# A change to a kernel

A Trainium2 kernel in raw Bass. Each change is traced through the code before it is run; then its result is given, and at the end why.

## The inputs

From the reference program:

~~~python
D_MODEL = 1024
BATCH = 1
SEQ = 512
DEPTH = 2
N_META = 16
D_MIX = D_MODEL
D_CONV = D_MIX // 2
CONV_WIDTH = 31
N_HEADS = 8
HEAD_DIM = 64
D_ATTN = N_HEADS * HEAD_DIM
N_IDX_HEADS = 8
IDX_DIM = 64
TOPK_MAX = 256
ROPE_THETA = 10000.0
Q_BLOCK = 64
POS_BLOCK = 128
LN_EPS = 1e-5
IDX_SCALE = IDX_DIM ** -0.5
IDX_W_SCALE = N_IDX_HEADS ** -0.5
DEEPNORM_ALPHA = (2.0 * DEPTH) ** 0.25
DEEPNORM_BETA = (8.0 * DEPTH) ** -0.25
IN_SIZES = [D_CONV, D_CONV, D_CONV, D_ATTN, D_ATTN, D_ATTN, D_ATTN,
            N_IDX_HEADS * IDX_DIM, IDX_DIM, N_IDX_HEADS]
D_IN = sum(IN_SIZES)
IN_SPLITS = [sum(IN_SIZES[:i + 1]) for i in range(len(IN_SIZES) - 1)]
DEPTH_2 = 1
GRID_W = 64
N_Q_HEADS = 8
N_KV_HEADS = 2
GQA_GROUP = N_Q_HEADS // N_KV_HEADS
ATTN_WIDTH = N_Q_HEADS * HEAD_DIM
KV_WIDTH = N_KV_HEADS * HEAD_DIM
Q_BLOCK_2 = 128
AXIAL_DIM = HEAD_DIM // 2
CHUNK = 128
N_GROUPS = 8
GMLP_WIDTH = 512
GROUP_DIM = GMLP_WIDTH // N_GROUPS
N_BRANCHES = 2
EPS = 1e-6
def setup_inputs(seed=0):
    out = dict(first_inputs(seed))
    for name, value in second_inputs(seed + 1).items():
        if name != "x":
            out[name + "_2"] = value
    return out
def setup_inputs(seed=0):
    import zlib
    import numpy as np
    out = dict(_drawn_inputs(seed))
    spreads = {}
    factors = {'conv_b': 8.0,
     'conv_ln_g': 8.0,
     'conv_ln_b': 8.0,
     'post_ln_g': 3.804,
     'post_ln_b': 3.414,
     'q_gain_2': 22.035,
     'k_gain_2': 8.0,
     'ln_v_gain_2': 23.06,
     'ln_v_bias_2': 57.509,
     'b_spatial_2': 22.08,
     'b_merge_2': 8.0}
    for name, (base, spread) in spreads.items():
        noise = np.random.default_rng([zlib.crc32(name.encode()), seed]).standard_normal(out[name].shape)
        drawn = base * np.exp(spread * noise) if base else spread * noise
        out[name] = __import__('jax').numpy.asarray(drawn.astype(out[name].dtype))
    for name, factor in factors.items():
        out[name] = (out[name] * factor).astype(out[name].dtype)
    return out
~~~

## The kernel

This version passes the check below. Parts that the changes do not touch are left out, as marked.

~~~python
from contextlib import ExitStack
import numpy as np
import concourse.bass as bass
from concourse import mybir
ALU = mybir.AluOpType
ACT = mybir.ActivationFunctionType
F32 = mybir.dt.float32
F32R = mybir.dt.float32r
BF16 = mybir.dt.bfloat16
P = 128
D = 1024
KD = D // P
SEQ = 512
META = 16
L = META + SEQ
PAD = 30
TAP_COUNT = PAD + 1
DC = 512
CT = DC // P
HEADS = 8
HD = 64
# ... lines 22 to 28 left out
IDX_W_SCALE = HEADS ** -0.5
# ... lines 30 to 33 left out
GD = DC // GROUPS
START = [0, 16, 144, 272, 400]
SIZE = [16, 128, 128, 128, 128]
END = [s + n for s, n in zip(START, SIZE)]
# ... lines 38 to 54 left out
def weight_stream():
# ... lines 56 to 90 left out
    for l in range(DEPTH):
        conv_input(l, 0)
        pairs(l, "qi")
        blocks.append(((l, "ki", 0), KD * (HD + HEADS), (l, "ki", 0)))
# ... lines 95 to 108 left out
    for c in range(0, 2 * KD, 2):
        blocks.append(((l, "gm", c), BLOCK, (l, "gm", c + 1)))
        uses.extend([(l, "gm", c), (l, "gm", c + 1)])
# ... lines 112 to 132 left out
def attention_items(l):
    return [(t, hd) for t in query_tiles(l) for hd in range(HEADS)]
# ... lines 135 to 170 left out
def attention_extras(l):
    tiles = list(query_tiles(l))
    n = len(attention_items(l))
    todo = {engine: [[] for _ in range(n)] for engine in ("pe", "act", "dve_middle", "dve", "pool")}
    for i, gate in enumerate(GATES_AHEAD):
        todo["dve"][i].append(gate)
    for i, gate in GATES_AT[l]:
        todo["pe"][i].append(gate)
        todo["act"][i].append(gate)
        todo["dve"][i + 1].append(gate)
    for i, first in enumerate(range(TAPS_AHEAD, len(TAPS), TAPS_PER_ITEM)):
        todo["dve"][i].append(("taps", first, first + TAPS_PER_ITEM))
    for t, i, forth, back in CONV_AT[l]:
        todo["pe"][i].append(("fwd", t, forth))
        todo["dve"][i + 1].append(("stats", t))
        todo["pool"][i + 1].append(("deviation", "conv", t))
        todo["dve"][i + 2].append(("norm", t))
        todo["pe"][i + 3].append(("back", t, back))
        todo["act"][i + 3].append(("affine", t))
        todo["dve"][i + 5].append(("y", "conv", t))
        todo["act"][i + 5].append(("hi", "conv", t))
        todo["pool"][i + 5].append(("lo", "conv", t))
    for j, t in enumerate(tiles[:-1]):
        i = (j + 1) * HEADS + 1
        todo["dve_middle"][i].append(("y", "attn", t))
        todo["act"][i].append(("hi", "attn", t))
        todo["pool"][i + 1].append(("lo", "attn", t))
    for i, key in SPLITS_AT[l]:
        for half in range(2):
            todo["act"][i + half].append(("split", NUMBER[(l, *key)], half))
        todo["pool"][i + 1].append(("weights", NUMBER[(l, *key)]))
    for i, part, t, buf in OUTPUT_AT[l]:
        todo["pe"][i].append(("wo", part, t, buf))
        todo["dve"][i + 1].append(("residual", part, t))
    for t, i in POST_AT[l]:
        todo["dve"][i].append(("aggregate", t))
        todo["pool"][i].append(("deviation", "post", t))
        todo["dve"][i + 1].append(("post", t))
        if l == DEPTH - 1:
            todo["act"][i + 1].append(("square", t))
            todo["pool"][i + 1].append(("input", t))
    todo["pe"][OUTPUT_CONV_AT[l]].append(("wo conv", 0))
    return todo
# ... lines 214 to 220 left out
        self.sem = sem
        self.counted = counted
        self.steps = {}
    def mark(self, step):
        assert step not in self.steps, step
        self.steps[step] = len(self.steps) + 1
        return self.sem
    def at(self, step):
        if self.counted is None:
            return 1
        return self.counted[step]
def build(nc, io, counted):
    with ExitStack() as ctx:
# ... lines 234 to 265 left out
        widx = sb("w_idx", [P, 4, HEADS])
# ... lines 267 to 302 left out
        SC_AT = where[0]
        score = sb("score", [P, SCORES])
        pt = [sb(f"probs_t{i}", [P, 640], at=SC_AT + 2560 * i) for i in range(2)]
# ... lines 306 to 318 left out
        v2 = sb("v2", [P, 4, 2 * HD])
        k2_hi = sb("k2_hi", [P, 2, SEQ], F32R)
        TABLES_AT = where[0]
# ... lines 322 to 334 left out
        pt2 = [sb(f"probs2_t{i}", [P, SEQ], at=TABLES_AT + 2048 * (1 + i)) for i in range(2)]
# ... lines 336 to 374 left out
        psum_full = signal("psum_full")
        act_took = signal("act_took")
# ... lines 377 to 402 left out
        def taken(use):
            if use[1] in ("O", "O2"):
                return y_made.sem, y_made.at((use[0], "attn", use[2]))
            by = dve_took if use[1] in TAKEN_BY_DVE else act_took
# ... lines 407 to 409 left out
        items2 = [(t, hd) for t in range(4) for hd in range(HEADS)]
        block = ctx.enter_context(nc.Block())
        @block.sync
        def _(sp):
            def load_weights(n):
                key, width, _ = BLOCKS[n]
                if n >= RING:
                    sp.wait_ge(psum_full.sem, psum_full.at(BLOCKS[n - RING][2]))
# ... lines 418 to 424 left out
            def load_post_ln(l):
                sp.wait_ge(psum_full.sem, psum_full.at((l, "fwd", 4)))
                sp.dma_start(ln_g[:, :], row(io["post_ln_g"][l], D)).then_inc(ln_loaded, 16)
                sp.dma_start(ln_b[:, :], row(io["post_ln_b"][l], D)).then_inc(ln_loaded, 16)
            def load_block2():
                sp.wait_ge(psum_full.sem, psum_full.at((DEPTH - 1, "fwd", 4)))
                for dst, src in (
# ... lines 432 to 434 left out
                ):
                    sp.dma_start(dst, src).then_inc(block2_loaded, 16)
                sp.dma_start(gain[:, :], row(io["norm_gain_2"][0], D)).then_inc(gain_loaded, 16)
            def load_mix():
                sp.wait_ge(normed.sem, normed.at((DEPTH - 1, "h", 4)))
                for dst, src in (
# ... lines 441 to 443 left out
                ):
                    sp.dma_start(dst, src).then_inc(mix_loaded, 16)
# ... lines 446 to 450 left out
            for dst, src in ((vec[:, :], io["vectors"]), (cos[:, :], io["rope_cos"]),
                             (sin[:, :], io["rope_sin"]), (ident[:, :], io["identity"])):
                sp.dma_start(dst, src).then_inc(consts_loaded, 16)
            for n in range(2, len(BLOCKS)):
                key = BLOCKS[n][0]
                if key == (0, "v", 0):
                    sp.dma_start(h[0:META, 0, :], io["meta_tokens"]).then_inc(h_loaded, 16)
# ... lines 458 to 471 left out
        def _(act):
# ... lines 473 to 486 left out
            def full(use):
                act.wait_ge(psum_full.sem, psum_full.at(use))
# ... lines 489 to 503 left out
            def take_channels(l, name, c):
                use = (l, name, c)
                first = META if l and name in ("q", "qi") else 0
                ps, _ = halves(use, first)
                if name == "a":
                    if l == 1:
                        act.wait_ge(tap_done.sem, tap_done.at((0, c, TAP_COUNT - 1)))
                    act.activation(pair(u[:, c, PAD:PAD + L]), ps, ACT.Copy, scale=0.5).then_inc(act_took.mark(use), 1)
                elif name == "g":
                    buf = shift_buffer(use)
                    act.activation(pair(buf[:, :]), ps, ACT.Tanh, scale=0.5).then_inc(act_took.mark(use), 1)
                else:
# ... lines 516 to 518 left out
                    if name == "q" and c == 0:
                        act.wait_ge(score_added.sem, score_added.at((l, HEADS - 1, 1)))
# ... lines 521 to 525 left out
                    got.then_inc(act_took.mark(use), 1)
                if (name, c) not in BESIDE_INDEX:
                    next_blocks(use)
            def take_index_keys(l):
# ... lines 530 to 532 left out
                if l == 1:
                    act.wait_ge(psum_full.sem, psum_full.at((0, "idx", HEADS - 1, 4)))
                act.activation(pair(ki[0:HD, :]), ps[0:HD], ACT.Copy)
                act.activation(pair(wit[HD:HD + HEADS, :]), ps[HD:HD + HEADS], ACT.Copy)
# ... lines 537 to 539 left out
                got.then_inc(act_took.mark(use), 1)
                next_blocks(use)
            def index_weights(l):
                use = (l, "wT", 0)
                ps = full(use)
                act.activation(widx[:, :, :], ps[:, 0, 0:4 * HEADS].rearrange("p (t x) -> p t x", t=4),
                               ACT.Copy, scale=IDX_W_SCALE).then_inc(act_took.mark(use), 1)
            def index_relu(l, first):
                for t, hd in [(t, first + odd) for t in INDEX_ORDER for odd in range(2)]:
# ... lines 549 to 553 left out
                    if END[t] <= 512:
                        src, dst = ps[:, 0, 0:END[t]], relu[n % 8][:, 0:END[t]]
                    else:
                        src, dst = ps[:, 0:2, 0:END[t] // 2], pair(relu[n % 8][:, 0:END[t]])
                    act.activation(dst, src, ACT.Relu, scale=IDX_SCALE).then_inc(act_took.mark(use), 1)
            def gate_tanh(l, name, c, half):
                use = (l, name, c, half)
                a, b = column_halves(META if l else 0)[half]
# ... lines 562 to 565 left out
            def take_v(l, t):
                use = (l, "v", t)
                ps = full(use)
                act.activation(v[0:SIZE[t], t, :], ps[0:SIZE[t], 0, :], ACT.Copy).then_inc(act_took.mark(use), 1)
# ... lines 570 to 577 left out
            def take_probs_t(l, i):
                t, hd = items[l][i]
                n = SIZE[t]
                use = (l, "PT", t, hd)
                act.wait_ge(psum_full.sem, psum_full.at(use))
                dst = pt[i % 2]
                if t == 0:
                    act.activation(dst[0:META, 0:n], bank["A"][0:META, 0, 0:n], ACT.Copy).then_inc(act_took.mark(use), 1)
                elif t < 4:
                    act.activation(dst[:, 0:t * P + n], bank["A"][:, 0, 0:t * P + n], ACT.Copy) \
                        .then_inc(act_took.mark(use), 1)
                else:
                    act.activation(dst[:, 0:t * P], bank["A"][:, 0, 0:t * P], ACT.Copy)
                    act.activation(dst[0:META, SEQ:SEQ + n], bank["B"][0:META, 1, 0:n], ACT.Copy) \
                        .then_inc(act_took.mark(use), 1)
# ... lines 593 to 598 left out
            def conv_affine(l, t):
# ... lines 600 to 608 left out
                got.then_inc(act_took.mark(use), 1)
                act.wait_ge(act_took.sem, act_took.at(use))
# ... lines 611 to 643 left out
            for l in range(DEPTH):
# ... lines 645 to 670 left out
                todo = extras[l]["act"]
                n = len(items[l])
                exps(l, 0)
                for i in range(n):
# ... lines 675 to 677 left out
                    for op in todo[i]:
# ... lines 679 to 706 left out
            def take_rows(name, t):
                use = (2, name, t)
                ps = full(use)
                if name == "q":
                    act.activation(qrow[t][:, 0:8, :], ps[:, 0, :].rearrange("p (h d) -> p h d", d=HD), ACT.Copy) \
                        .then_inc(act_took.mark(use), 1)
                elif name == "kv":
                    act.activation(qrow[t][:, 8:10, :], ps[:, 0, 0:P].rearrange("p (h d) -> p h d", d=HD), ACT.Copy)
                    act.activation(v2[:, t, :], ps[:, 0, P:2 * P], ACT.Copy).then_inc(act_took.mark(use), 1)
                elif name == "vin":
                    act.activation(vv[:, t, :], ps[:, 0, :], ACT.Gelu_apprx_tanh).then_inc(act_took.mark(use), 1)
                elif name == "u":
                    act.activation(ug[:, t, :], ps[:, 0, :], ACT.Gelu_apprx_tanh).then_inc(act_took.mark(use), 1)
                else:
                    act.activation(sgb[t][:, :], ps[:, 0, :], ACT.Silu).then_inc(act_took.mark(use), 1)
                next_blocks(use)
            def take_gates(name, c):
                use = (2, name, c)
                ps = full(use)
                if name == "ga":
                    act.activation(sga[:, c, :], ps[:, 0, :], ACT.Silu).then_inc(act_took.mark(use), 1)
                else:
                    if c == 0:
                        act.wait_ge(normed.sem, normed.at((2, "ug", 3)))
                    act.activation(tg[:, c, :], ps[:, 0, :], ACT.Tanh, scale=0.5, bias=bmerge[:, c:c + 1]) \
                        .then_inc(act_took.mark(use), 1)
            def take_qk_t(t):
# ... lines 734 to 737 left out
                for odd in range(2):
                    part = slice(HD * odd, HD * odd + HD)
                    act.activation(q2[t // 2][part, :, t % 2, odd, :],
                                   ps[part, 0, :].rearrange("p (c n) -> p c n", n=P), ACT.Copy)
                for g in range(2):
                    for s in range(2):
                        got = act.activation(k2_hi[HD * s:HD * s + HD, g, P * t:P * t + P],
                                             ps[HD * g:HD * g + HD, 1, 0:P], ACT.Copy)
                got.then_inc(hi_made.mark(use), 1)
            def exps2(i):
                t, hd = items2[i]
                use = (2, "S2", t, hd)
                act.wait_ge(rsum_made.sem, rsum_made.at((2, "max", i)))
                act.activation(e2[i % 3][:, :], psum(use)[:, 0, :], ACT.Exp, bias=nmax[:, i % 4:i % 4 + 1],
                               accum_out=psums[:, i % 4:i % 4 + 1]).then_inc(act_took.mark(use), 1)
            def take_probs2_t(i):
                t, hd = items2[i]
# ... lines 755 to 761 stand in the diff
                if part == "gm":
                    ps = full((2, "gmT", t))
                    act.activation(mlp_hi[:, :, c0:c1], ps[:, 0, :].rearrange("p (c n) -> p c n", n=P), ACT.Copy) \
                        .then_inc(hi_made.mark((2, "gm", t)), 1)
                else:
                    act.wait_ge(y_made.sem, y_made.at((2, "attn", t)))
                    act.activation(attn_hi[:, :, c0:c1], yt2[t % 2][:, :].rearrange("p (c n) -> p c n", n=P), ACT.Copy) \
                        .then_inc(hi_made.mark((2, "attn", t)), 1)
            def y2_hi(d):
                act.wait_ge(y_made.sem, y_made.at((2, "y", d)))
                act.activation(xhi[:, d, 0:SEQ], yt2[d % 2][:, :], ACT.Copy).then_inc(hi_made.mark((2, "y", d)), 1)
            for name in ("kv", "q"):
                for t in range(4):
                    take_rows(name, t)
            for name in ("vin", "u", "gb"):
                for t in range(4):
                    take_rows(name, t)
                    if name == "u":
                        take_qk_t(t)
            for c in range(CT):
                take_gates("ga", c)
                next_blocks((2, "ga", c))
            n, waiting = len(items2), []
            exps2(0)
# ... lines 786 to 795 stand in the diff
                    part_hi("attn", i // HEADS - 1)
                if waiting:
                    split_hi(*waiting.pop(0))
            assert not waiting
            part_hi("attn", 3)
            next_blocks((2, "yb", 0))
            for d in range(KD):
                if d == 4:
                    next_blocks((2, "ya", 3))
                    next_blocks((2, "yb", 4))
                y2_hi(d)
            next_blocks((2, "ya", 7))
            next_blocks((2, "wo", 0, 0))
            for t in range(4):
                act.wait_ge(dve_took.sem, dve_took.at((2, "wo", 1, t)))
                act.activation(tg[:, 2 * t:2 * t + 2, :], h[:, t + 1, :].rearrange("p (a b) -> p a b", a=2), ACT.Square,
                               accum_out=psums[:, t:t + 1]).then_inc(exp_made.mark(("out", t)), 1)
        @block.gpsimd
        def _(pool):
# ... lines 815 to 822 left out
            def reciprocal_deviation(step, src, n, rows, slot, scale, eps):
                pool.tensor_scalar(veps[0:rows, slot:slot + n], src, scale, eps, ALU.mult, ALU.add) \
# ... lines 825 to 843 left out
            pool.memset(mask[0:META, MASK0_AT:MASK0_AT + META], 0.0).then_inc(set_up.mark("mask"), 1)
            pool.wait_ge(set_up.sem, set_up.at("mask"))
            pool.affine_select(out=mask[0:META, MASK0_AT:MASK0_AT + META],
                               in_=mask[0:META, MASK0_AT:MASK0_AT + META], compare_op=ALU.is_ge, fill=HIDE,
                               base=0, pattern=[[-1, META]], channel_multiplier=1) \
# ... lines 849 to 852 left out
            for l in range(DEPTH):
                for use in USES[USES.index((l, "a", 0)):USES.index((l, "q", 0))]:
                    next_blocks(use)
                for t in INDEX_ORDER:
                    a = SCORE_AT[t] + START[t]
                    pool.wait_ge(score_added.sem, score_added.at((l, HEADS - 1, t)))
# ... lines 859 to 889 left out
            def unit_scale(name, t):
                h0, h1 = (0, HEADS) if name == "q" else (HEADS, HEADS + 2)
# ... lines 892 to 912 left out
            for c in range(2 * KD):
                next_blocks((2, "gm", c))
# ... lines 915 to 922 left out
        def _(pe):
# ... lines 924 to 944 left out
            def channel_weights(l, name, c):
                if name == "ki":
                    n, width, cols, at = NUMBER[(l, "ki", 0)], HD + HEADS, HD + HEADS, 0
# ... lines 948 to 951 left out
            def product(ps, w, cols, at, pieces):
                for kt in range(KD):
                    for wp, xp in PASSES:
                        for i, a, b in pieces:
                            mm = pe.matmul(ps[0:cols, i, 0:b - a], w[wp][:, kt, at:at + cols], x[xp][:, kt, a:b],
                                           start=(kt == 0 and wp + xp == 0), stop=(kt == KD - 1 and wp == 1))
                return mm
            def pieces_of(l, name):
                (a, m), (_, b) = column_halves(META if l and name in ("zc", "za", "q", "qi") else 0)
                return (0, a, m), (1, m, b)
            def channels(l, name, c, buf=None):
                use = (l, name, c)
                w, cols, at = channel_weights(l, name, c)
                pieces = ((0, META, L),) if l == 2 else pieces_of(l, name)
                ps = claim(use, buf or next_buf("AB"))
                product(ps, w, cols, at, pieces).then_inc(psum_full.mark(use), 1)
            def gate_half(l, name, c, half, buf):
# ... lines 969 to 972 left out
                product(ps, w, cols, at, ((0, a, b),)).then_inc(psum_full.mark(use), 1)
            def rows(use, first_block, act_parts, c0, n_blocks, width=DC, at=0, kts=4, waits=None, banks=None):
                ps = claim(use, *(banks or (next_buf("AB"),)))
                for half in range(n_blocks):
                    w = [part[:, :].rearrange("p (k c) -> p k c", k=kts) for part in weights(first_block + half)]
                    for kk in range(kts):
# ... lines 979 to 981 left out
                        for wp, xp in PASSES:
                            mm = pe.matmul(ps[:, 0, 0:width], act_parts[xp][:, kt, c0:c0 + P], w[wp][:, kk, at:at + width],
                                           start=(kt == 0 and wp + xp == 0), stop=(kt == KD - 1 and wp == 1))
                mm.then_inc(psum_full.mark(use), 1)
            def index_weights(l):
                use = (l, "wT", 0)
                ps = claim(use, next_buf("CD"))
                pe.wait_ge(act_took.sem, act_took.at((l, "ki", 0)))
                for t in MAIN:
                    mm = pe.transpose(ps[:, 0, (t - 1) * HEADS:t * HEADS], wit[HD:HD + HEADS, START[t]:END[t]],
                                      ident[HD:HD + HEADS, HD:HD + HEADS])
                mm.then_inc(psum_full.mark(use), 1)
            def logits(uses, banks, qs, ks_of, hd, t):
# ... lines 995 to 999 left out
                for i, (a, b) in enumerate(pieces):
                    for odd in range(2):
                        s = HD * odd
                        mm = pe.matmul(banks[odd][0:SIZE[t], i, 0:b - a], qs[s:s + HD, hd // 2, START[t]:END[t]],
                                       ks_of[s:s + HD, a:b], start=True, stop=True)
                        if i == len(pieces) - 1:
                            mm.then_inc(psum_full.mark(uses[odd]), 1)
            def index_scores(l, hd):
                pe.wait_ge(rope_made.sem, rope_made.at((l, "ki", "copy")))
                pe.wait_ge(rope_made.sem, rope_made.at((l, "qi", hd // 2)))
                for t in INDEX_ORDER:
                    uses = [(l, "idx", hd + odd, t) for odd in range(2)]
                    if t == 4:
                        banks = [claim(use, "CD"[odd]) for odd, use in enumerate(uses)]
                    else:
                        buf = {3: index_buf[0], 2: "C", 1: "D"}[t]
                        banks = [claim(use, buf, (odd,)) for odd, use in enumerate(uses)]
                    logits(uses, banks, qi, ki, hd, t)
            def attention_logits(l, i):
                t, hd = items[l][i]
                uses = [(l, "S", t, hd + odd) for odd in range(2)]
                banks = [claim(use, "CD"[odd], (0,) if t < 4 else (0, 1)) for odd, use in enumerate(uses)]
                logits(uses, banks, q, k[:, hd // 2, :], hd, t)
            def turn_probs(l, i):
                t, hd = items[l][i]
                n = SIZE[t]
                use = (l, "PT", t, hd)
                main = claim(use, "A", (0,))
                if t == 4:
                    claim(use, "B", (1,))
                pe.wait_ge(probs_made.sem, probs_made.at((l, i)))
                src = e[i % 4]
                for j in range(1, t + 1):
                    pe.transpose(main[:, 0, (j - 1) * P:(j - 1) * P + n], src[0:n, START[j]:END[j]], ident[0:n, 0:n])
                if t < 4:
                    meta = main[0:META, 0, t * P:t * P + n]
                else:
                    meta = bank["B"][0:META, 1, 0:n]
                pe.transpose(meta, src[0:n, 0:META], ident[0:n, 0:n]).then_inc(psum_full.mark(use), 1)
            def probs_times_v(l, i):
                t, hd = items[l][i]
# ... lines 1041 to 1056 stand in the diff
                ps = claim(use, buf, (1,))
                n = SIZE[t]
                for c in range(CT):
                    pe.wait_ge(tap_done.sem, tap_done.at((l, c, TAP_COUNT - 1)))
                    mm = pe.transpose(ps[0:n, 0, c * P:c * P + P], acc[:, c, START[t]:END[t]], ident[:, :])
                mm.then_inc(psum_full.mark(use), 1)
            def turn_conv_back(l, t, buf):
                use = (l, "back", t)
                ps = claim(use, buf, (1,))
                n = SIZE[t]
                pe.wait_ge(dve_took.sem, dve_took.at((l, "fwd", t)))
                for c in range(CT):
                    mm = pe.transpose(ps[:, 0, c * P:c * P + n], cnorm[t][0:n, c * P:c * P + P], ident[0:n, 0:n])
                mm.then_inc(psum_full.mark(use), 1)
            def turn_rows(l, t):
                use = (l, "xT", t)
# ... lines 1073 to 1075 left out
                src = h[0:n, t, :] if l == 0 else hn[t % 2][0:n, :]
                for kt in range(KD):
                    mm = pe.transpose(ps[:, kt // 4, kt % 4 * P:kt % 4 * P + n], src[:, kt * P:kt * P + P], ident[0:n, 0:n])
                mm.then_inc(psum_full.mark(use), 1)
            def output_half(l, n, half, t, ps):
# ... lines 1081 to 1084 left out
                for kk in range(4):
                    kt = half * 4 + kk
                    for wp, xp in PASSES:
                        mm = pe.matmul(ps, x[xp][:, kt, START[t]:START[t] + P], w[wp][:, kk, 0:DC],
                                       start=(kt == 0 and wp + xp == 0), stop=(kt == KD - 1 and wp == 1))
                return mm
            def output_rows(l, n, t, buf, bank_=1):
                use = (l, "wo", n, t)
                ps = claim(use, buf, (bank_,))[:, 0, :]
                mm = output_half(l, n, 0, t, ps)
                if (n, t) == (1, 3):
                    mm.then_inc(psum_full.mark((l, "wo", 1, 3, "conv")), 1)
                output_half(l, n, 1, t, ps).then_inc(psum_full.mark(use), 1)
            def output_conv(l, n):
                ps = claim((l, "wo", n, 4), OUTPUT_BANK[n], (1,))[:, 0, :]
                output_half(l, n, 0, 4, ps).then_inc(psum_full.mark((l, "wo", n, 4, "conv")), 1)
            def output_attn(l, n):
                output_half(l, n, 1, 4, bank[OUTPUT_BANK[n]][:, 1, :]).then_inc(psum_full.mark((l, "wo", n, 4)), 1)
            def x_ready(l, t):
                pe.wait_ge(dve_took.sem, dve_took.at((l, "xT", t)))
            for l in range(DEPTH):
                if l == 0:
# ... lines 1107 to 1110 left out
                    def term(c, kt, wp, xp):
                        for i, a, b in pieces:
                            mm = pe.matmul(banks[c][0:cols, i, 0:b - a], w[wp][:, kt, P * c:P * c + cols], x[xp][:, kt, a:b],
                                           start=(kt == 0 and wp + xp == 0), stop=(kt == KD - 1 and wp == 1))
                        return mm
# ... lines 1116 to 1122 left out
                    for c in (0, 1):
                        for kt in range(KD):
# ... lines 1125 to 1129 left out
                            mm = term(c, kt, 1, 0)
                        mm.then_inc(psum_full.mark(uses[c]), 1)
                    channels(0, "g", 0)
                else:
# ... lines 1134 to 1148 left out
                    for use, ps, w, cols, at, second in (started[0], started[2], started[1]):
                        product(ps, w, cols, at, (second,)).then_inc(psum_full.mark(use), 1)
# ... lines 1151 to 1153 left out
                channels(l, "ki", 0)
                beside, index_buf[0] = next_buf("AB"), "AB"[(turn["AB"] + 1) % 2]
                for i, (name, c) in enumerate(BESIDE_INDEX):
                    channels(l, name, c, buf=beside)
                    if i == 0:
                        index_weights(l)
                    index_scores(l, 2 * i)
                for name in ("q", "k"):
                    for c in range(CT):
                        channels(l, name, c)
                for t in TILES:
                    rows((l, "v", t), NUMBER[(l, "v", 0)], x, START[t], 2)
                todo = extras[l]["pe"]
                n = len(items[l])
                for gate, buf in zip(GATES_AHEAD, GATE_BANKS_AHEAD):
                    gate_half(l, *gate, buf)
# ... lines 1170 to 1179 stand in the diff
                        elif op[0] == "fwd":
                            turn_conv(l, *op[1:])
                        elif op[0] == "back":
                            turn_conv_back(l, *op[1:])
                        elif op[0] == "wo":
# ... lines 1185 to 1194 stand in the diff
                    turn_rows(l, 1)
                output_rows(l, 1, 3, "A", 0)
                if l < DEPTH - 1:
                    turn_rows(l, 0)
                    turn_rows(l, 1)
                output_attn(l, 0)
                turn_rows(l, 2)
                output_attn(l, 1)
            SPARE = "B", (1,)
            def merge_gate(c):
                use = (2, "gm", c)
                w, cols, at = channel_weights(2, "gm", c)
                ps = claim(use, *SPARE)
                product(ps, w, cols, at, ((0, META, L),)).then_inc(psum_full.mark(use), 1)
            def turn_qk(t):
                use = (2, "qkT", t)
                ps = claim(use, next_buf("CD"))
                pe.wait_ge(normed.sem, normed.at((2, "rope", t)))
                src = qrot[t][:, :, :].rearrange("p h d -> p (h d)")
                for c in range(5):
                    mm = pe.transpose(ps[:, c // 4, c % 4 * P:c % 4 * P + P], src[:, c * P:c * P + P], ident[:, :])
                mm.then_inc(psum_full.mark(use), 1)
            def mix_positions(pair_):
# ... lines 1218 to 1222 left out
                for i in range(2):
                    g = 2 * pair_ + i
                    mm = pe.matmul(ps[:, i, 0:4 * GD], wst[:, g, :], vv[:, :, g * GD:g * GD + GD], start=True, stop=True)
                mm.then_inc(psum_full.mark(use), 1)
            def turn_mlp(t):
# ... lines 1228 to 1231 left out
                for c in range(CT):
                    mm = pe.transpose(ps[:, 0, c * P:c * P + P], ug[:, t, c * P:c * P + P], ident[:, :])
                mm.then_inc(psum_full.mark(use), 1)
            def logits2(i):
                t, hd = items2[i]
                use = (2, "S2", t, hd)
                ps = claim(use, "CD"[i // 2 % 2], (i % 2,))
                rows_ = q2[t // 2][:, hd // 2, t % 2, hd % 2, :]
                pe.matmul(ps[:, 0, :], rows_, k2_hi[:, hd // 4, :], start=True, stop=False)
                pe.matmul(ps[:, 0, :], rows_, k2_lo[:, hd // 4, :], start=False, stop=True) \
                    .then_inc(psum_full.mark(use), 1)
            def turn_probs2(i):
                t, hd = items2[i]
                use = (2, "PT2", t, hd)
                ps = claim(use, "A", (i % 2,))
                pe.wait_ge(probs_made.sem, probs_made.at((2, i)))
                for j in range(4):
                    mm = pe.transpose(ps[:, 0, j * P:j * P + P], e2[i % 3][:, j * P:j * P + P], ident[:, :])
                mm.then_inc(psum_full.mark(use), 1)
# ... lines 1251 to 1262 stand in the diff
                w = [part[:, :].rearrange("p (k c) -> p k c", k=CT) for part in weights(n)]
                parts = (attn_hi, attn_lo) if name == "ya" else (mlp_hi, mlp_lo)
                ps = claim(use, buf or next_buf("AB"))
                for kt in range(CT):
                    for wp, xp in PASSES:
                        mm = pe.matmul(ps[:, 0, :], w[wp][:, kt, d % 4 * P:d % 4 * P + P], parts[xp][:, kt, :],
                                       start=(kt == 0 and wp + xp == 0), stop=(kt == CT - 1 and wp == 1))
                mm.then_inc(psum_full.mark(use), 1)
            for t in range(4):
                x_ready(1, t + 1)
                rows((2, "kv", t), NUMBER[(2, "kv", 0)], x, META + P * t, 1, 2 * P, 0, KD)
                if t < 2:
                    turn_rows(1, t + 3)
            for t in range(4):
                rows((2, "q", t), NUMBER[(2, "q", 0)], x, META + P * t, 2)
            for name in ("vin", "u", "gb"):
                for t in range(4):
                    rows((2, name, t), NUMBER[(2, name, 0)], x, META + P * t, 2)
                    if name == "u":
                        turn_qk(t)
            turn["CD"] = 1
            for c in range(CT):
# ... lines 1285 to 1303 stand in the diff
                branch("yb", d, None if d else "C")
                if d == 0:
                    for t in range(4):
                        pe.wait_ge(lo_made.sem, lo_made.at((2, "attn", t)))
                branch("ya", d)
            for half in range(2):
                for t in range(4):
                    def merged(kt):
                        pe.wait_ge(lo_made.sem, lo_made.at((2, "y", kt)))
                    rows((2, "wo", half, t), NUMBER[(2, "wo", half, 0)], x, P * t, 2,
                         waits=merged if half + t == 0 else None)
        @block.vector
        def _(dve):
            def full(use):
                dve.wait_ge(psum_full.sem, psum_full.at(use))
                return psum(use)
            def pair(ap):
                return ap.rearrange("p (a b) -> p a b", a=2)
            def gate_conv_input(l, c):
                buf = xs[SHIFT_AT[(l, "g", c)] % 4]
                dve.wait_ge(act_took.sem, act_took.at((l, "g", c)))
                dve.scalar_tensor_tensor(u[:, c, PAD:PAD + L], buf[:, :], 1.0, u[:, c, PAD:PAD + L],
                                         ALU.add, ALU.mult).then_inc(u_made.mark((l, c)), 1)
            def conv(l, first, last):
                x0 = META if l else 0
                for c, tap in TAPS[first:last]:
                    at = V_CONVW + (l * TAP_COUNT + tap) * CT + c
                    w = vec[:, at:at + 1]
                    src = u[:, c, tap + x0:tap + L]
                    dst = acc[:, c, x0:L]
                    if tap == 0:
                        dve.wait_ge(u_made.sem, u_made.at((l, c)))
                        b = vec[:, V_CONVB + l * CT + c:V_CONVB + l * CT + c + 1]
                        got = dve.tensor_scalar(dst, src, w, b, ALU.mult, ALU.add)
                    else:
                        dve.wait_ge(tap_done.sem, tap_done.at((l, c, tap - 1)))
                        got = dve.scalar_tensor_tensor(dst, src, w, dst, ALU.mult, ALU.add)
                    got.then_inc(tap_done.mark((l, c, tap)), 1)
            def rope(l, name, c):
                use = (l, name, c)
                first = META if l and name in ("q", "qi") else 0
# ... lines 1345 to 1347 left out
                dve.wait_ge(act_took.sem, act_took.at(use))
# ... lines 1349 to 1357 left out
            def add_scores(l, first):
                if first == 0:
                    dve.wait_ge(act_took.sem, act_took.at((l, "wT", 0)))
                for t, hd in [(t, first + odd) for t in INDEX_ORDER for odd in range(2)]:
                    dve.wait_ge(act_took.sem, act_took.at((l, "idx", hd, t)))
                    dst = score[:, SCORE_AT[t]:SCORE_AT[t] + END[t]]
                    src = relu[(hd * 4 + t - 1) % 8][:, 0:END[t]]
                    w = widx[:, t - 1, hd:hd + 1]
                    if hd == 0:
                        got = dve.tensor_scalar(dst, src, w, 0.0, ALU.mult, ALU.add)
                    else:
                        dve.wait_ge(score_added.sem, score_added.at((l, hd - 1, t)))
                        got = dve.scalar_tensor_tensor(dst, src, w, dst, ALU.mult, ALU.add)
# ... lines 1371 to 1384 left out
                        dve.wait_ge(topk_max.sem, topk_max.at((l, "cut")))
# ... lines 1386 to 1409 left out
            def masked_logits(l, i):
# ... lines 1411 to 1416 left out
                if i >= 4:
                    dve.wait_ge(psum_full.sem, psum_full.at((l, "PT", *items[l][i - 4])))
# ... lines 1419 to 1421 left out
                if END[t] <= 512:
                    src = ps[0:n, 0, 0:END[t]]
                else:
                    src, m, dst = ps[0:n, 0:2, 0:END[t] // 2], pair(m), pair(dst)
                dve.tensor_tensor_reduce(dst, src, m, -SCALE, 3.0e38, ALU.add, ALU.min,
# ... lines 1427 to 1436 left out
            def gate(l, name, c, half):
                use = (l, name, c, half)
                a, b = column_halves(META if l else 0)[half]
# ... lines 1440 to 1443 left out
            def y_part(l, part, t):
# ... lines 1445 to 1450 left out
                if part == "attn":
                    use = (l, "O", t)
                    ps = full(use)
                    _, middle = column_halves(META if l else 0)[0]
# ... lines 1455 to 1458 left out
                else:
# ... lines 1460 to 1464 left out
                    _, middle = column_halves(META if l else 0)[0]
# ... lines 1466 to 1496 left out
            def second_input(t):
                l = DEPTH - 1
                dve.wait_ge(normed.sem, normed.at((l, "h", t)))
                if t > 2:
                    dve.wait_ge(psum_full.sem, psum_full.at((l, "xT", t - 2)))
# ... lines 1502 to 1505 left out
            def x_lo(l, t):
# ... lines 1507 to 1509 left out
                src = psum(use)[:, :, :].rearrange("p a (k n) -> p (a k) n", n=P)[:, :, 0:n]
                dve.tensor_tensor(xlo[:, :, START[t]:END[t]], src, xhi[:, :, START[t]:END[t]].bitcast(F32),
# ... lines 1512 to 1528 left out
            for l in range(DEPTH):
# ... lines 1530 to 1543 left out
                todo = [("q", c) for c in range(CT)] + [("k", c) for c in range(CT)]
                def between(r):
                    if r > 1 and (r - 2) % 3 < 2 and todo:
                        rope(l, *todo.pop(0))
                topk(l, between)
                for name, c in todo:
                    rope(l, name, c)
                middle, todo = extras[l]["dve_middle"], extras[l]["dve"]
# ... lines 1552 to 1554 left out
                for i in range(n):
# ... lines 1556 to 1560 left out
                    for op in todo[i]:
# ... lines 1562 to 1620 left out
            def qk_squares(t, name):
                h0, h1 = (0, HEADS) if name == "q" else (HEADS, HEADS + 2)
                row, step = qrow[t][:, h0:h1, :], (2, name + "sq", t)
                dve.wait_ge(act_took.sem, act_took.at((2, "q" if name == "q" else "kv", t)))
# ... lines 1625 to 1652 left out
            def v_rows(t):
                step = (2, "v", t)
                row = vv[:, t, :]
                dve.wait_ge(act_took.sem, act_took.at((2, "vin", t)))
# ... lines 1657 to 1667 left out
            def qk_lo(t):
# ... lines 1669 to 1671 left out
                for odd in range(2):
                    part, other = slice(HD * odd, HD * odd + HD), slice(HD - HD * odd, P - HD * odd)
                    tile = q2[t // 2][:, :, t % 2, odd, :]
# ... lines 1675 to 1682 left out
            def u_rows(t):
                dve.wait_ge(act_took.sem, act_took.at((2, "gb", t)))
                dve.wait_ge(act_took.sem, act_took.at((2, "u", t)))
# ... lines 1686 to 1696 left out
            def mlp_low(t):
                use = (2, "gmT", t)
                dve.wait_ge(hi_made.sem, hi_made.at((2, "gm", t)))
                c0, c1 = P * t, P * t + P
                dve.tensor_tensor(mlp_lo[:, :, c0:c1], psum(use)[:, 0, :].rearrange("p (c n) -> p c n", n=P),
                                  mlp_hi[:, :, c0:c1].bitcast(F32), ALU.subtract).then_inc(dve_took.mark(use), 1)
            def max2(i):
                t, hd = items2[i]
                ps = full((2, "S2", t, hd))
                if i >= 4:
                    dve.wait_ge(act_took.sem, act_took.at((2, "S2", *items2[i - 4])))
                dve.tensor_reduce(nmax[:, i % 4:i % 4 + 1], ps[:, 0, :], mybir.AxisListType.X, ALU.max, negate=True) \
                    .then_inc(rsum_made.mark((2, "max", i)), 1)
            def normalise2(i):
                t, hd = items2[i]
                dve.wait_ge(act_took.sem, act_took.at((2, "S2", t, hd)))
# ... lines 1713 to 1716 left out
            def attn2_part(t):
                use = (2, "O2", t)
                dve.wait_ge(psum_full.sem, psum_full.at((2, "PV2", t, HEADS - 1)))
# ... lines 1720 to 1754 left out
            for t in range(4):
                qk_rows(t)
            for t in range(4):
                v_rows(t)
            for t in range(4):
                qk_lo(t)
            for t in range(4):
                u_rows(t)
            for pair_ in range(4):
                mlp_gate(pair_)
            n = len(items2)
            max2(0)
            max2(1)
            for i in range(n):
                normalise2(i)
                if i > 1 and i % HEADS == 1:
# ... lines 1771 to 1778 stand in the diff
            attn2_lo(3)
            for d in range(KD):
                merge(d)
                if d:
                    merge_lo(d - 1)
            merge_lo(KD - 1)
            for t in range(4):
                last_residual(0, t)
            for t in range(4):
                last_residual(1, t)
                if t:
                    last_norm(t - 1)
            last_norm(3)
        out = {name: s.steps for name, s in signals.items()}
        out["psum"] = psum_of
# ... lines 1794 to 1817 left out
def pack_weights(i):
    sizes = [512, 512, 512, 512, 512, 512, 512, 512, 64, 8]
    names = ["a", "g", "zc", "q", "k", "v", "za", "qi", "ki", "wi"]
    at = dict(zip(names, np.cumsum([0] + sizes)))
    names2 = ["q", "kv", "ga", "u", "vin", "gb", "gm"]
    at2 = dict(zip(names2, np.cumsum([0, 512, 256, 512, 512, 512, 512])))
    out = np.empty((len(BLOCKS), P, BLOCK), np.asarray(i["w_in"]).dtype)
    for n, (key, _, _) in enumerate(BLOCKS):
        l, name, x = key[0], key[1], key[2]
        if l < DEPTH:
# ... lines 1828 to 1832 left out
            elif name == "ki":
                out[n] = column_block(w, at["ki"], HD + HEADS)
# ... lines 1835 to 1883 left out
~~~

## The check

Each version is built for the chip and then run in the instruction-level simulator with its race detector on. The run must end, and the outputs must be finite and agree with the reference within bounds. A version can fail by a data race, a semaphore race, a deadlock, NaN or inf, wrong values, a read of memory that it has not written, or a refusal by the build. The simulator fills memory that was never written with NaN and refuses most reads of bytes that still belong to an earlier tile.

## Change 1, to the kernel above

~~~diff
--- before.py
+++ after.py
@@ -755,7 +755,7 @@
                 use = (2, "PT2", t, hd)
                 ps = full(use)
                 if i >= 2:
-                    act.wait_ge(psum_full.sem, psum_full.at((2, "PV2", *items2[i - 2])))
+                    act.wait_ge(psum_full.sem, psum_full.at((2, "PV2", *items2[i - i % 2 - 1])))
                 act.activation(pt2[i % 2][:, :], ps[:, 0, :], ACT.Copy).then_inc(act_took.mark(use), 1)
             def part_hi(part, t):
                 c0, c1 = P * t, P * t + P
@@ -786,10 +786,10 @@
             for i in range(n):
                 if i + 1 < n:
                     exps2(i + 1)
-                if i % 2 and i < 8:
-                    part_hi("gm", i // 2)
                 take_probs2_t(i)
-                if i % 2 == 0:
+                if i % 2 == 0 and 2 <= i <= 8:
+                    part_hi("gm", i // 2 - 1)
+                if i % 2:
                     take_gates("gm", i // 2)
                     waiting += [(m, half) for m in SPLIT_AT.get((2, "gm", i // 2), []) for half in range(2)]
                 if i > 1 and i % HEADS == 1:
@@ -1041,16 +1041,18 @@
                 n = SIZE[t]
                 use = (l, "O", t)
                 ps = claim(use, "B", (0,)) if hd == 0 else bank["B"]
-                pe.wait_ge(act_took.sem, act_took.at((l, "PT", t, hd)))
-                s = HD * (hd % 2)
-                out = ps[s:s + HD, 0, hd // 2 * P:hd // 2 * P + n]
-                src = pt[i % 2]
-                mm = pe.matmul(out, v[0:META, 0, hd * HD:hd * HD + HD], src[0:META, t * P:t * P + n],
-                               start=True, stop=(t == 0))
-                for j in range(1, t + 1):
-                    mm = pe.matmul(out, v[:, j, hd * HD:hd * HD + HD], src[:, (j - 1) * P:(j - 1) * P + n],
-                                   start=False, stop=(j == t))
-                if hd == HEADS - 1:
+                pe.wait_ge(act_took.sem, act_took.at((l, "PT", t, hd + 1)))
+                for j in [0] + list(range(1, t + 1)):
+                    for odd in range(2):
+                        s, col = HD * odd, (hd + odd) * HD
+                        src = pt[odd]
+                        if j == 0:
+                            keys, probs = v[0:META, 0, col:col + HD], src[0:META, t * P:t * P + n]
+                        else:
+                            keys, probs = v[:, j, col:col + HD], src[:, (j - 1) * P:(j - 1) * P + n]
+                        mm = pe.matmul(ps[s:s + HD, 0, hd // 2 * P:hd // 2 * P + n], keys, probs,
+                                       start=(j == 0), stop=(j == t))
+                if hd == HEADS - 2:
                     mm.then_inc(psum_full.mark(use), 1)
             def turn_conv(l, t, buf):
                 use = (l, "fwd", t)
@@ -1170,10 +1172,7 @@
                 for c in range(CT):
                     pe.wait_ge(rope_made.sem, rope_made.at((l, "q", c)))
                     pe.wait_ge(rope_made.sem, rope_made.at((l, "k", c)))
-                attention_logits(l, 0)
-                for i in range(n):
-                    if i % 2 == 0 and i + 2 < n:
-                        attention_logits(l, i + 2)
+                def woven(i):
                     for op in todo[i]:
                         if op[0] in ("za", "zc"):
                             gate_half(l, *op, "AB"[op[1] % 2])
@@ -1185,10 +1184,17 @@
                             output_rows(l, *op[1:])
                         else:
                             output_conv(l, *op[1:])
+                attention_logits(l, 0)
+                for i in range(0, n, 2):
+                    if todo[i] and i + 2 < n:
+                        attention_logits(l, i + 2)
                     turn_probs(l, i)
-                    if i:
-                        probs_times_v(l, i - 1)
-                probs_times_v(l, n - 1)
+                    if not todo[i] and i + 2 < n:
+                        attention_logits(l, i + 2)
+                    woven(i)
+                    turn_probs(l, i + 1)
+                    woven(i + 1)
+                    probs_times_v(l, i)
                 turn["AB"] = 1
                 output_conv(l, 1)
                 if l == DEPTH - 1:
@@ -1251,12 +1257,14 @@
             def probs_times_v2(i):
                 t, hd = items2[i]
                 ps = claim((2, "O2", t), "B", (0,)) if hd == 0 else bank["B"]
-                pe.wait_ge(act_took.sem, act_took.at((2, "PT2", t, hd)))
-                s, g = HD * (hd % 2), hd // 4
+                pe.wait_ge(act_took.sem, act_took.at((2, "PT2", t, hd + 1)))
+                g = hd // 4
                 for j in range(4):
-                    mm = pe.matmul(ps[s:s + HD, 0, hd // 2 * P:hd // 2 * P + P], v2[:, j, g * HD:g * HD + HD],
-                                   pt2[i % 2][:, j * P:j * P + P], start=(j == 0), stop=(j == 3))
-                mm.then_inc(psum_full.mark((2, "PV2", t, hd)), 1)
+                    for odd in range(2):
+                        s = HD * odd
+                        mm = pe.matmul(ps[s:s + HD, 0, hd // 2 * P:hd // 2 * P + P], v2[:, j, g * HD:g * HD + HD],
+                                       pt2[odd][:, j * P:j * P + P], start=(j == 0), stop=(j == 3))
+                mm.then_inc(psum_full.mark((2, "PV2", t, hd + 1)), 1)
             def branch(name, d, buf=None):
                 use = (2, name, d)
                 n = NUMBER[(2, name, d - d % 4)]
@@ -1285,19 +1293,20 @@
                 channels(2, "ga", c)
                 mix_positions(c)
             n = len(items2)
-            for i in range(3):
+            for i in range(4):
                 logits2(i)
-            for i in range(n):
-                if i + 3 < n:
-                    logits2(i + 3)
-                if i % 2 == 0:
+            merge_gate(0)
+            for i in range(0, n, 2):
+                turn_probs2(i)
+                turn_probs2(i + 1)
+                if i:
                     merge_gate(i // 2)
-                if i % 2 and i < 8:
+                if i + 4 < n:
+                    logits2(i + 4)
+                    logits2(i + 5)
+                probs_times_v2(i)
+                if i < 8:
                     turn_mlp(i // 2)
-                turn_probs2(i)
-                if i:
-                    probs_times_v2(i - 1)
-            probs_times_v2(n - 1)
             for t in range(4):
                 pe.wait_ge(dve_took.sem, dve_took.at((2, "gmT", t)))
             for d in range(KD):
@@ -1771,8 +1780,8 @@
                     attn2_part(i // HEADS - 1)
                 if i + 2 < n:
                     max2(i + 2)
-                if i % 2 and i < 8:
-                    mlp_low(i // 2)
+                if i % 2 == 0 and 2 <= i <= 8:
+                    mlp_low(i // 2 - 1)
                 if i > 2 and i % HEADS == 2:
                     attn2_lo(i // HEADS - 1)
             attn2_part(3)
~~~

### Trace

1. Hunks in order.
 - Act `take_probs2_t`: the wait guarding `pt2[i % 2]` moves to PV2 of item `i - i % 2 - 1`.
 - Act block 2 loop: `part_hi("gm")` moves to items 2, 4, 6, 8; `take_gates("gm")` moves to odd items, after the take.
 - PE `probs_times_v`: two heads per call, bank B0, sources `pt[odd]`, `O` marked at `hd == HEADS - 2`.
 - PE block 1 loop: pairs of items, `woven` now behind `turn_probs`; logits issued before or behind PT(i), depending on `todo[i]`.
 - PE `probs_times_v2`: the same pairing, with one PV2 mark per pair.
 - PE block 2 loop: four logits ahead, pairs, `merge_gate(0)` hoisted.
 - DVE: `mlp_low` moves to items 2, 4, 6, 8.

2. Paired PV in one bank. Even head: partitions 0..63. Odd head: 64..127. Both use columns `hd // 2 * P` of B0. Order for t=1: j=0 even start, j=0 odd start, j=1 even, j=1 odd. Does the second start erase the first sum? The Trainium skill's PSUM page limits the clearing to the bank times the quadrants written, here 0-1 against 2-3, so the groups are independent. A later pair's start clears bits of finished groups only, and their data stays. Both meta matmuls contract rows 0..15, so no new row-tile pairing appears between the halves. For t=0 start and stop are both true at j=0. Operands keep their shapes; `col = (hd + odd) * HD` ends at 512.

3. `O` mark. At hd=6 the last matmul is odd=1, j=t. The TensorE page says that matmuls complete in program order, so its increment covers both heads and all earlier calls.

4. Reuse of `pt` in block 1. Act's `take_probs_t(i)` waits only on PT(i). New queue: PT0, PT1, PV(0,1), PT2, PT3, PV(2,3). PT2 full implies PV(0,1) complete, so `pt[0]` is free. PT3 lies behind it, so `pt[1]` is free. PV waits for item i+1's take, and Act's counter is in order, so both halves are written. The last pair behaves the same way.

5. Can PT before `woven` lock block 1? PT(i+1) claims A0 and needs Act's take of i. Act lines 675 to 677 are unseen; the printed block 2 loop has exps then take. Gates, statistics and residuals from PE's item i sit at DVE's item i+1, so `probs_made(i)` needs woven work of at most i-1, already queued. PE work in `woven(i)` has S(i+2), S(i+3) ahead of it on both branches, and PT(i) besides. Gates never delay the O claim: PV(8) claims B0 and needs `y_made` for tile 0, made in DVE's middle at item 9; its O was marked by the pair (6,7), earlier than before.

6. Empty `todo[i]`: PT(i) precedes logits(i+2). This hangs only if DVE masks i+2 before normalising i. Lines 1556 to 1560 hold that order and are left out. Block 2's printed DVE loop normalises first. No finding can be drawn. For t=4 PT also claims B1; a woven op on B1 then needs Act's take of PT(i), and the next PT needs DVE's item i+1, whose inputs S(i+1) and S(i+3) are already queued. The table of woven buffers is unseen.

7. `e[i % 4]`: masking of i waits PT(i-4) full, and PT order is unchanged. That reuse stays guarded.

8. PV2 indices. For i=2 the key is item 1, for i=3 item 1, for i=4 item 3, for i=31 item 29. Marks are `(t, hd + 1)` with hd even: items 1, 3, ..., 31. Every key exists, `attn2_part` waits on head 7, which exists too. `g = hd // 4` is the same for both heads of a pair.

9. Block 2, first trip. S2(0..3) fill C0, C1, D0, D1. `merge_gate(0)` takes B1. PT2(0) and PT2(1) use A0, A1 and need exps 0 and 1, whose maxima need S2(0), S2(1). Logits 4 and 5 claim C0, C1, released by those exps. PV(0) needs take(1), preceded on Act by exps2(2); max2(2) is at DVE item 0 with S2(2) queued. `turn_mlp(0)`, if it claims B1 (lines unseen), needs gate 0 taken, which Act does at item 1.

10. Trip i=2. PT2(2) needs normalise 2. PT2(3) needs DVE item 3, behind `mlp_low(0)`, which needs `part_hi("gm", 0)` at Act item 2 behind take(2). Take(2) needs PT2(2) and PV2 of item 1, both queued. max2(4) at DVE item 2 has S2(4) from trip 0. `merge_gate(1)` follows, and Act takes it at item 3. No cycle.

11. Trip i=8 and the last trip. PV(8) claims O2 for t=1 and needs `attn2_part(0)` at DVE item 9. That follows `mlp_low(3)` at item 8, fed by Act item 8 and `turn_mlp(3)` from trip 6. Take(9) precedes `part_hi("attn", 0)`; exps2(10) has S2(10) from trip 6. Gates: 0 outside, then 1..15 at i=2..30; Act takes 0..15 at items 1..31. Last logits: i=26 issues 30 and 31.

12. `e2[i % 3]`: exps2(i) follows take(i-2) on Act, which waited PT2(i-2), hence PT2(i-3) is complete. Pairing leaves this intact. `nmax` and `psums` have four slots, guarded by the unchanged waits.

13. `assert not waiting`: does a split land at item 31? Each split is two halves, popped one per item. The printed explicit keys yb0, ya3, yb4, ya7, wo00 all fit "the use after the last use of block m-4". Gate blocks end at odd c, so by that pattern their keys are even c; the last, 14, is taken at item 29 and popped at 29 and 30. The list empties. Block gm 8, keyed at gm 2, is split at items 5 and 6, ahead of PE's trip 16. `SPLIT_AT` itself is unseen.

14. Forecast. No printed line yields a race, a missing key or a wrong sum. The riskiest new access is the interleaved accumulation in B0, closed by the quadrant split `s = HD * odd`; next is `pt2` reuse, closed by the wait on `i - i % 2 - 1`. A residual risk of a hang stays in the left-out block 1 loops. The version is expected to pass.

Verdict before the run: it passes the check (chance of passing: 82 in 100).

### Result

The version passed the check. It also gave the right result on a Trainium2 chip.

## Why change 1 passed

A near version deadlocked:

~~~text
DeadlockException: Deadlock detected!
simulate(): machine quiescent with 46 timeline(s) still parked — deadlock:
  core 0 I-11910: parked on SemWait { wait: SyncWait { sync_type: semaphore, id: 124, ant_name: Some("hi_made"), wait_mode: sem_ge_imm, wait_value: Some(39), wait_reg: None }, receive_overhead_ns: 7 }
  core 0 I-1594: parked on SemWait { wait: SyncWait { sync_type: semaphore, id: 121, ant_name: Some("psum_full"), wait_mode: sem_ge_imm, wait_value: Some(395), wait_reg: None }, receive_overhead_ns: 8 }
[cut]
~~~

From that version to this one:

~~~diff
--- before.py
+++ after.py
@@ -787,8 +787,8 @@
                 if i + 1 < n:
                     exps2(i + 1)
-                if i % 2 and i < 8:
-                    part_hi("gm", i // 2)
                 take_probs2_t(i)
-                if i % 2 == 0:
+                if i % 2 == 0 and 2 <= i <= 8:
+                    part_hi("gm", i // 2 - 1)
+                if i % 2:
                     take_gates("gm", i // 2)
                     waiting += [(m, half) for m in SPLIT_AT.get((2, "gm", i // 2), []) for half in range(2)]
@@ -1296,11 +1296,13 @@
             for i in range(4):
                 logits2(i)
+            merge_gate(0)
             for i in range(0, n, 2):
                 turn_probs2(i)
                 turn_probs2(i + 1)
-                if 2 <= i and i + 2 < n:
-                    logits2(i + 2)
-                    logits2(i + 3)
-                merge_gate(i // 2)
+                if i:
+                    merge_gate(i // 2)
+                if i + 4 < n:
+                    logits2(i + 4)
+                    logits2(i + 5)
                 probs_times_v2(i)
                 if i < 8:
@@ -1779,6 +1781,6 @@
                 if i + 2 < n:
                     max2(i + 2)
-                if i % 2 and i < 8:
-                    mlp_low(i // 2)
+                if i % 2 == 0 and 2 <= i <= 8:
+                    mlp_low(i // 2 - 1)
                 if i > 2 and i % HEADS == 2:
                     attn2_lo(i // HEADS - 1)
~~~

The fragile place is the first trips of block 2. `probs_times_v2(0)` waits for Act's take of item 1, and `turn_mlp(0)` stands behind it on PE. In the near version Act at item 1 ran `part_hi("gm", 0)` before `take_probs2_t(1)`. It waited for `gmT` 0, which PE issues only after PV(0), which waits for that take: a cycle. DVE then waits in `mlp_low(0)` for `hi_made`, likely the parked wait for 39. The `psum_full` wait for 395 is likely Act's on `gmT` 0.

Here `take_probs2_t(i)` comes first and `part_hi("gm", i // 2 - 1)` starts at item 2. `mlp_low` must move too: left at DVE item 1, it would precede `normalise2(2)`, which PT2(2), take(2) and so `part_hi` need (not run).

The PE hunk removes a second cycle, which the near version never reached. There `turn_probs2(3)` preceded `logits2(4)`, while DVE runs `max2(4)` before `normalise2(3)`. Now trip 0 issues logits 4 and 5.

The rule comes from the code: each engine's stream stops at its first unmet wait, so no wait may need work queued behind it on a cycle of engines. The message confirms the deadlock but names no pair.

The trace in hindsight. Steps 9 and 10 decided it. Step 9 sees that before take(1) Act has only exps2(2), so PV(0) and then `turn_mlp(0)` can run. Step 10 follows `mlp_low(0)` to `part_hi("gm", 0)` behind take(2), and finds S2(4) queued from trip 0. Both cycles of the near version are closed there.

Steps 5 and 6 rested on left-out block 1 loops and tables, and step 9 on `turn_mlp`'s unseen claim. Step 13 inferred the keys of `SPLIT_AT` from a pattern. The result settles these: block 1 ends and `assert not waiting` holds.

To carry over. When matmuls are paired so that one PE wait covers two items, walk the first two trips on every engine and check that no work moved behind the pair feeds something the other engines queue ahead of what the pair waits for.
